# Reordered opening matmuls of the V block, a split state update in the SSD scan step, and a VectorE inverse root for the group norm

A Trainium2 kernel in Tile, reviewed for correctness before it was run.

## The reference

~~~python
import jax, jax.numpy as jnp
from jax import lax
import numpy as np
D_MODEL = 1024
BATCH = 1
SEQ = 1024
DEPTH = 1
GM_WIDTH = D_MODEL
GM_GROUPS = 8
GM_GROUP_DIM = GM_WIDTH // GM_GROUPS
GM_CHUNK = 128
SSM_D_INNER = 2 * D_MODEL
SSM_HEAD_DIM = 64
SSM_HEADS = SSM_D_INNER // SSM_HEAD_DIM
SSM_GROUPS = 8
SSM_HEADS_PER_GROUP = SSM_HEADS // SSM_GROUPS
SSM_STATE = 128
SSM_CONV = 4
SSM_CHUNK = 128
SSM_CONV_DIM = SSM_D_INNER + 2 * SSM_GROUPS * SSM_STATE
N_BRANCH = 2
SPLITS = (
    GM_WIDTH,
    2 * GM_WIDTH,
    3 * GM_WIDTH,
    3 * GM_WIDTH + SSM_D_INNER,
    3 * GM_WIDTH + SSM_D_INNER + SSM_CONV_DIM,
    3 * GM_WIDTH + SSM_D_INNER + SSM_CONV_DIM + SSM_HEADS,
    3 * GM_WIDTH + SSM_D_INNER + SSM_CONV_DIM + SSM_HEADS + D_MODEL,
)
N_IN = 3 * GM_WIDTH + SSM_D_INNER + SSM_CONV_DIM + SSM_HEADS + N_BRANCH * D_MODEL
EPS = 1e-6
kernel_name = "hybrid_gmlp_ssd_gated_merge"
def rms_norm(x, w):
    xf = x.astype(jnp.float32)
    y = xf * lax.rsqrt(jnp.mean(xf * xf, axis=-1, keepdims=True) + EPS)
    return (y * w.astype(jnp.float32)).astype(x.dtype)
def layer_norm(x, w, b):
    xf = x.astype(jnp.float32)
    mu = jnp.mean(xf, axis=-1, keepdims=True)
    var = jnp.mean(jnp.square(xf - mu), axis=-1, keepdims=True)
    y = (xf - mu) * lax.rsqrt(var + EPS)
    return (y * w.astype(jnp.float32) + b.astype(jnp.float32)).astype(x.dtype)
def spatial_gating(u, v, ln_w, ln_b, w_s, b_s):
    b, s, _ = v.shape
    v = layer_norm(v, ln_w, ln_b)
    v = v.reshape(b, s // GM_CHUNK, GM_CHUNK, GM_GROUPS, GM_GROUP_DIM)
    mask = jnp.tril(jnp.ones((GM_CHUNK, GM_CHUNK), dtype=bool))
    w = jnp.where(mask[None], w_s, jnp.zeros_like(w_s))
    mixed = jnp.einsum('gts,bnsgd->bntgd', w, v) + b_s.T[None, None, :, :, None]
    return u * mixed.reshape(b, s, GM_WIDTH)
def causal_depthwise_conv(x, w, bias):
    k, ch = w.shape
    out = lax.conv_general_dilated(
        x, w[:, None, :], window_strides=(1,), padding=[(k - 1, 0)],
        dimension_numbers=('NWC', 'WIO', 'NWC'), feature_group_count=ch)
    return out + bias
def segsum_exp(a):
    t = a.shape[-1]
    cs = jnp.cumsum(a, axis=-1)
    diff = cs[..., :, None] - cs[..., None, :]
    mask = jnp.tril(jnp.ones((t, t), dtype=bool))
    return jnp.exp(jnp.where(mask, diff, -jnp.inf))
def ssd_scan(x, dt, a, bmat, cmat):
    b, s, h, p = x.shape
    q = SSM_CHUNK
    nc = s // q
    g, r, n = SSM_GROUPS, SSM_HEADS_PER_GROUP, SSM_STATE
    xd = (x * dt[..., None]).reshape(b, nc, q, g, r, p)
    adt = jnp.moveaxis((dt * a).astype(jnp.float32).reshape(b, nc, q, g, r), 2, -1)
    a_cs = jnp.cumsum(adt, axis=-1)
    bc = bmat.reshape(b, nc, q, g, n)
    cc = cmat.reshape(b, nc, q, g, n)
    decay = segsum_exp(adt)
    cb = jnp.einsum('bclgn,bcsgn->bcgls', cc, bc)
    y_diag = jnp.einsum('bcgls,bcgrls,bcsgrp->bclgrp', cb, decay, xd)
    decay_to_end = jnp.exp(a_cs[..., -1:] - a_cs)
    chunk_states = jnp.einsum('bcsgn,bcgrs,bcsgrp->bcgrpn', bc, decay_to_end, xd).astype(jnp.float32)
    chunk_decay = jnp.exp(a_cs[..., -1])
    def step(state, inp):
        cs, cd = inp
        return state * cd[..., None, None] + cs, state
    init = jnp.zeros((b, g, r, p, n), jnp.float32)
    _, prev_states = lax.scan(step, init, (jnp.moveaxis(chunk_states, 1, 0), jnp.moveaxis(chunk_decay, 1, 0)))
    prev_states = jnp.moveaxis(prev_states, 0, 1)
    y_off = jnp.einsum('bclgn,bcgrpn,bcgrl->bclgrp', cc, prev_states, jnp.exp(a_cs))
    return (y_diag + y_off).reshape(b, s, h, p).astype(x.dtype)
def hybrid_layer(x, c, ada_w, ada_b, norm_w, w_in, gm_ln_w, gm_ln_b, gm_ws, gm_bs,
                 conv_w, conv_b, dt_bias, a_log, d_skip, ssm_norm_w, w_proj_a, w_proj_b, w_out):
    b, s, _ = x.shape
    mod = jax.nn.silu(c) @ ada_w + ada_b
    shift, scale, gate = jnp.split(mod, 3, axis=-1)
    h = rms_norm(x, norm_w) * (1 + scale[:, None, :]) + shift[:, None, :]
    proj = h @ w_in
    gm_u, gm_v, gm_z, ssm_z, xbc, dt_raw, g_a, g_b = jnp.split(proj, SPLITS, axis=-1)
    y_a = spatial_gating(jax.nn.gelu(gm_u), jax.nn.gelu(gm_v), gm_ln_w, gm_ln_b, gm_ws, gm_bs) * jax.nn.silu(gm_z)
    xbc = jax.nn.silu(causal_depthwise_conv(xbc, conv_w, conv_b))
    xs, bm, cm = jnp.split(xbc, (SSM_D_INNER, SSM_D_INNER + SSM_GROUPS * SSM_STATE), axis=-1)
    dt = jax.nn.softplus((dt_raw + dt_bias).astype(jnp.float32))
    a = -jnp.exp(a_log.astype(jnp.float32))
    xh = xs.reshape(b, s, SSM_HEADS, SSM_HEAD_DIM)
    y_b = ssd_scan(xh, dt, a, bm.reshape(b, s, SSM_GROUPS, SSM_STATE), cm.reshape(b, s, SSM_GROUPS, SSM_STATE))
    y_b = y_b + xh * d_skip[:, None]
    yz = (y_b.reshape(b, s, SSM_D_INNER) * jax.nn.silu(ssm_z)).reshape(b, s, SSM_GROUPS, SSM_D_INNER // SSM_GROUPS)
    y_b = rms_norm(yz, ssm_norm_w.reshape(SSM_GROUPS, -1)).reshape(b, s, SSM_D_INNER)
    merged = jax.nn.sigmoid(g_a) * (y_a @ w_proj_a) + jax.nn.sigmoid(g_b) * (y_b @ w_proj_b)
    return x + gate[:, None, :] * (merged @ w_out)
def setup_inputs(seed: int = 0) -> dict:
    key = jax.random.key(seed)
    ks = jax.random.split(key, 24)
    nrm = jax.random.normal
    L, D = DEPTH, D_MODEL
    dt0 = jnp.exp(jax.random.uniform(ks[10], (L, SSM_HEADS), minval=np.log(1e-3), maxval=np.log(1e-1)))
    return {
        "x": nrm(ks[0], (BATCH, SEQ, D), jnp.float32),
        "c": nrm(ks[1], (BATCH, D), jnp.float32),
        "ada_w": nrm(ks[2], (L, D, 3 * D), jnp.float32) * D ** -0.5,
        "ada_b": 0.01 * nrm(ks[3], (L, 3 * D), jnp.float32),
        "norm_w": 1.0 + 0.1 * nrm(ks[4], (L, D), jnp.float32),
        "w_in": nrm(ks[5], (L, D, N_IN), jnp.float32) * D ** -0.5,
        "gm_ln_w": 1.0 + 0.1 * nrm(ks[6], (L, GM_WIDTH), jnp.float32),
        "gm_ln_b": 0.01 * nrm(ks[7], (L, GM_WIDTH), jnp.float32),
        "gm_ws": nrm(ks[8], (L, GM_GROUPS, GM_CHUNK, GM_CHUNK), jnp.float32) * GM_CHUNK ** -0.5,
        "gm_bs": 1.0 + 0.1 * nrm(ks[9], (L, GM_GROUPS, GM_CHUNK), jnp.float32),
        "conv_w": nrm(ks[11], (L, SSM_CONV, SSM_CONV_DIM), jnp.float32) * SSM_CONV ** -0.5,
        "conv_b": 0.01 * nrm(ks[12], (L, SSM_CONV_DIM), jnp.float32),
        "dt_bias": dt0 + jnp.log(-jnp.expm1(-dt0)),
        "a_log": jnp.log(jax.random.uniform(ks[13], (L, SSM_HEADS), minval=1.0, maxval=16.0)),
        "d_skip": 1.0 + 0.1 * nrm(ks[14], (L, SSM_HEADS), jnp.float32),
        "ssm_norm_w": 1.0 + 0.1 * nrm(ks[15], (L, SSM_D_INNER), jnp.float32),
        "w_proj_a": nrm(ks[16], (L, GM_WIDTH, D), jnp.float32) * GM_WIDTH ** -0.5,
        "w_proj_b": nrm(ks[17], (L, SSM_D_INNER, D), jnp.float32) * SSM_D_INNER ** -0.5,
        "w_out": nrm(ks[18], (L, D, D), jnp.float32) * D ** -0.5,
        "final_norm_w": 1.0 + 0.1 * nrm(ks[19], (D,), jnp.float32),
    }
def reference(x, c, ada_w, ada_b, norm_w, w_in, gm_ln_w, gm_ln_b, gm_ws, gm_bs, conv_w, conv_b,
              dt_bias, a_log, d_skip, ssm_norm_w, w_proj_a, w_proj_b, w_out, final_norm_w):
    for i in range(DEPTH):
        x = hybrid_layer(x, c, ada_w[i], ada_b[i], norm_w[i], w_in[i], gm_ln_w[i], gm_ln_b[i],
                         gm_ws[i], gm_bs[i], conv_w[i], conv_b[i], dt_bias[i], a_log[i], d_skip[i],
                         ssm_norm_w[i], w_proj_a[i], w_proj_b[i], w_out[i])
    return rms_norm(x, final_norm_w)
_drawn_inputs = setup_inputs
def setup_inputs(seed=0):
    import zlib
    import numpy as np
    out = dict(_drawn_inputs(seed))
    spreads = {}
    factors = {'ada_b': 5.493,
     'gm_ln_w': 3.422,
     'gm_ln_b': 39.527,
     'conv_b': 24.003,
     'd_skip': 20.294,
     'gm_bs': 2.72}
    for name, (base, spread) in spreads.items():
        noise = np.random.default_rng([zlib.crc32(name.encode()), seed]).standard_normal(out[name].shape)
        drawn = base * np.exp(spread * noise) if base else spread * noise
        out[name] = __import__('jax').numpy.asarray(drawn.astype(out[name].dtype))
    for name, factor in factors.items():
        out[name] = (out[name] * factor).astype(out[name].dtype)
    return out
~~~

## The kernel before

This version passed the check below.

Parts that the change does not touch are left out, as marked.

~~~python
from contextlib import ExitStack
import concourse.bass as bass
import concourse.tile as tile
from concourse import mybir
from concourse._compat import with_exitstack
from concourse.masks import make_identity
F32 = mybir.dt.float32
F32R = mybir.dt.float32r
I32 = mybir.dt.int32
AF = mybir.ActivationFunctionType
ALU = mybir.AluOpType
PSUM = bass.MemoryType.PSUM
DRAM = bass.MemoryType.DRAM
P = 128
D = 1024
S = 1024
KT = D // P
NCH = S // P
NG = 8
HPG = 4
NH = 32
HD = 64
EPS = 1e-6
COL_U, COL_V, COL_ZG = 0, 1024, 2048
COL_Z = 3072
COL_XBC = 5120
COL_DT = 9216
COL_GA, COL_GB = 9248, 10272
# ... lines 29 to 35 left out
):
    nc = tc.nc
    V, A, G, PE = nc.vector, nc.scalar, nc.gpsimd, nc.tensor
# ... lines 39 to 42 left out
    dram = ctx.enter_context(tc.tile_pool(name="dram", bufs=1, space=DRAM))
    def dt_(shape, name):
        return dram.tile(shape, F32, name=name, tag=name)
# ... lines 46 to 54 left out
    wb_d = [dram.tile([P, 5, 2, 512], F32, name=f"wb_d{k}", tag=f"wb_d{k}") for k in range(KT)]
    s_d = [dt_([P, 4, 6, 256], f"s_d{g}") for g in range(NG)]
    const = ctx.enter_context(tc.tile_pool(name="const", bufs=1))
    def cst(shape, name, dt=F32):
        return const.tile(shape, dt, name=name, tag=name)
    edge = ctx.enter_context(tc.tile_pool(name="edge", bufs=1, side="right"))
    def edg(shape, name):
        return edge.tile(shape, F32, name=name, tag=name)
    pin = tc.keep_in_program_order
    def mm(acc, l, r, first=True, last=True):
        pin(PE.matmul(acc, l, r, start=first, stop=last))
    def tp(dst, src, idn):
# ... lines 67 to 107 left out
    hpool = tc.tile_pool(name="hpool", bufs=1, reuse_waits="tile")
    hp = hpool.__enter__()
    BN = ("b11", "t1", "t2", "b22", "t3", "b21", "t4")
    bop = {}
    for nm in BN:
        bop[nm] = [[hp.tile([P, 512], F32R, name=f"{nm}{v}{k}", tag=f"{nm}{v}{k}") for k in range(4)] for v in "hl"]
    KS = (0, 4, 1, 5, 2, 6, 3, 7)
    W0 = 256
    NB0 = 2
    ps0 = tc.tile_pool(name="ps0", bufs=1, space=PSUM)
    psum0 = ps0.__enter__()
    def ax(name, tag="pm"):
        return psum0.tile([P, 512], F32, name=name, tag=tag, bufs=2 if tag == "px" else 1)
# ... lines 121 to 125 left out
    w4pool = tc.tile_pool(name="w4pool", bufs=1, side="right", reuse_waits="tile")
    w4p = w4pool.__enter__()
    w4 = [w4p, 6]
    def wide(name, dt=F32):
        return w4[0].tile([P, S], dt, name=name, tag="w4", bufs=w4[1])
    with tc.tile_pool(name="p0", bufs=1, reuse_waits="tile") as p0:
# ... lines 132 to 134 left out
        accw = [psum0.tile([P, 1024], F32, name=f"acc{i}", tag=f"acc{i}") for i in range(NB0)]
        accs = [[t[:, 0:512], t[:, 512:1024]] for t in accw]
        xt = [p0.tile([P, D], F32, name=f"x{t}", tag=f"x{t}") for t in range(NCH)]
        aw, wk = {}, {}
        pms, mds, hhs = {}, {}, {}
        def aw_tile(n):
            return p0.tile([P, KT, 2, P], F32, name=f"aw{n}", tag="aw", bufs=2)
# ... lines 142 to 148 left out
        pk = p0.tile([P, P], F32, name="pk", tag="pk")
        V.memset(pk, 0.0)
        scz = p0.tile([P, KT, 32], F32, name="scz", tag="scz")
        V.memset(scz, 0.0)
        pkb = p0.tile([P, 2, P], F32, name="pkb", tag="pkb")
# ... lines 154 to 165 left out
        def load_w0(n):
            k = KS[n]
            raw = p0.tile([P, W0], F32, name=f"w0r{n}", tag="w0r", bufs=2)
            hi = p0.tile([P, W0], F32R, name=f"w0h{n}", tag="w0h", bufs=2)
            lo = p0.tile([P, W0], F32R, name=f"w0l{n}", tag="w0l", bufs=2)
# ... lines 171 to 185 left out
        wd = p0.tile([P, KT, NH], F32, name="wd", tag="wd")
# ... lines 187 to 203 left out
        def matvec(n):
# ... lines 205 to 209 left out
            row = p0.tile([P, 256], F32, name=f"row{n}", tag="row", bufs=2)
            pin(V.tensor_copy(row, pm[:, 0:256]) if n == 0 else A.copy(row, pm[:, 0:256]))
            mds[n] = row
        def modulation(n):
# ... lines 214 to 216 left out
            md = p0.tile([P, 2], F32, name=f"md{n}", tag="md", bufs=3)
# ... lines 218 to 289 left out
        sq0 = p0.tile([P, NCH], F32, name="sq0", tag="sq0")
        rs = p0.tile([P, NCH], F32, name="rs", tag="rs")
        junk = p0.tile([P, D], F32, name="junk", tag="junk")
# ... lines 293 to 375 left out
    wpool = tc.tile_pool(name="wpool", bufs=1, reuse_waits="tile")
    wp = wpool.__enter__()
    wspool = tc.tile_pool(name="wspool", bufs=1, reuse_waits="tile")
    wsp = wspool.__enter__()
    gmpool = tc.tile_pool(name="gmpool", bufs=1, side="right", reuse_waits="tile")
    gm = gmpool.__enter__()
    gxpool = tc.tile_pool(name="gxpool", bufs=1, side="right", reuse_waits="tile")
# ... lines 383 to 392 left out
    def bank(name):
        if pairs_done:
            pairs_done.append(name)
            if len(pairs_done) % 4 == 2:
                return psum.tile([P, 512], F32, name=name, tag="px", bufs=2)
        return psum.tile([P, 512], F32, name=name, tag="bk", bufs=6)
# ... lines 399 to 408 left out
    def wt(name, tag, bufs, dt=F32R):
        return (wsp if tag == "ws" else wp).tile([P, 512], dt, name=name, tag=tag, bufs=bufs)
    def pair_weights(name, c1, c2):
# ... lines 412 to 432 left out
        return ops
    def product(ps, l, bn, first=True):
        (lh, ll), (rh, rl) = l, bop[bn]
        for n, (lw, r) in enumerate(((lh, rh), (lh, rl), (ll, rh))):
# ... lines 437 to 441 left out
    def pair(name, ops, done1, done2, after=None, whole=False):
        keep = pin if name in first_c1 and not p2r else lambda i: i
        after = after or (lambda n: None)
        def out(f, *a):
            with tc.high_priority():
                keep(f(*a))
        def p2():
            pz = bank(f"z{name}")
            product(pz, ops["p2"], "b21")
            out(V.tensor_add, c1[:, 0:512], c1[:, 0:512], pz)
        px = psum.tile([P, 512], F32, name=f"x{name}", tag="px", bufs=2)
# ... lines 453 to 459 left out
        p5 = c2[:, 512:1024] if p2r else gm.tile([P, 512], F32, name=f"p5{name}", tag="p5")
# ... lines 461 to 493 left out
    bsb = gm.tile([P, D], F32, name="bsb", tag="bsb")
    first_c1 = {}
    wst = None
    bst = gx.tile([P, NCH, 2, 6], F32, name="bst", tag="bst")
    mv = gx.tile([P, NCH, 2], F32, name="mv", tag="mv")
    vr = gx.tile([P, 3, NCH], F32, name="vr", tag="vr")
# ... lines 500 to 576 left out
    def mix_weights2(wsn):
        nonlocal wst
        wst = gx.tile([P, NG, P], F32, name="wst", tag="wst")
# ... lines 580 to 595 left out
    def gate_part(ks):
# ... lines 597 to 605 left out
        if ks[-1] == KT - 1:
            gb = gm.tile([P, D], F32, name="gb", tag="bsb")
# ... lines 608 to 618 left out
    WO = {"b11": 0, "b21": 1, "b22": 2, "t3": 3, "t1": 4, "t4": 5, "t2": 6}
# ... lines 620 to 641 left out
    WB = {"p5": 0, "p7": 1, "p6": 2, "p3": 3, "p4": 4}
    quarters = [(k, j) for k in range(KT) for j in range(4)]
    wbr = {}
    def wb_load(i):
        k, j = quarters[i]
        wbr[i] = raw = pre.tile([P, 4, P], F32, name=f"wbr{i}", tag="wbr", bufs=2)
        for k0, t in ((k, raw[:, 0:4:3]), (k + KT, raw[:, 1:3])):
            load(t, w_proj_b[k0 * P : (k0 + 1) * P, :].rearrange("p (b j c) -> p j b c", b=2, j=4)[:, j])
    def wb_parts(i, name, at, n, t):
        hl = pre.tile([P, n, 2, P], F32R, name=f"{name}{i}", tag=name)
        A.copy(hl[:, :, 0], t)
        later(1, wb_low, i, hl, at, n, t)
    def wb_low(i, hl, at, n, t):
        k, j = quarters[i]
        V.tensor_sub(hl[:, :, 1], t, f32(hl[:, :, 0]))
# ... lines 657 to 671 left out
    def v_block():
        V_OPS = (("p1", "b11", "x"), ("p5", "t1", "y"), ("p6", "t2", "x"), ("p3", "b22", "y"), ("p7", "t3", "x"),
                 ("p2", "b21", "y"), ("p4", "t4", "x"))
        units = [(nm, k) for nm, _, _ in V_OPS for k in range(4)]
        kept, wops, pair_of = {}, {}, {}
        early = 6
        def quadrant(nm, k):
# ... lines 679 to 682 left out
        def loads(u):
            nm, k = units[u]
            live[0] += 2 if nm in ("p5", "p7") else 1
            pair_of[u] = [quadrant(q, k) for q in {"p1": ("11",), "p5": ("21", "22"), "p6": ("11",), "p3": ("12",),
                                                    "p7": ("11", "21"), "p2": ("12",), "p4": ("22",)}[nm]]
        def operands(u):
            nm, k = units[u]
            q = pair_of.pop(u)
            keep = pin if u < early else lambda i: i
            t = q[-1]
            if nm == "p5":
                keep(V.tensor_add(t, q[0], t))
                kept[k] = t
            elif nm == "p6":
                t = kept[k]
                keep(V.tensor_sub(t, t, q[0]))
            elif nm == "p3":
                t = kept.pop(k)
                keep(V.tensor_sub(t, q[0], t))
            elif nm == "p7":
                keep(V.tensor_sub(t, q[0], t))
            hi, lo = wt(f"{nm}v{k}h", "wh", 8), wt(f"{nm}v{k}l", "wl", 8)
            keep(A.copy(hi, t))
            keep(V.tensor_sub(lo, t, f32(hi)))
            wops[u] = hi, lo
            live[0] -= {"p1": 1, "p5": 1, "p6": 1, "p3": 2, "p7": 2, "p2": 1, "p4": 1}[nm]
            ahead()
        live, loaded = [0], [0]
        def ahead():
            while loaded[0] < len(units) and live[0] + (2 if units[loaded[0]][0] in ("p5", "p7") else 1) <= 8:
                loads(loaded[0])
                loaded[0] += 1
        LEAD = 3
# ... lines 716 to 722 left out
        ps = {"x": [psum.tile([P, 512], F32, name=f"vx{j}", tag="px", bufs=2) for j in range(2)]}
        ps["x"] += [bank(f"vx{j}") for j in (2, 3)]
        res = {}
        def result(nm):
# ... lines 727 to 735 left out
                store(v_d[4 * c : 4 * c + 4].rearrange("g p q -> p g q")[:, :, (rows + j) * P : (rows + j + 1) * P],
                      w[:, j * 512 : (j + 1) * 512].rearrange("p (g q) -> p g q", g=4))
        def emptied(nm):
            with tc.high_priority():
                for j in range(4):
                    b = ps["x" if nm in ("p1", "p6", "p7", "p4") else "y"][j]
                    if nm in ("p1", "p5", "p6", "p4"):
                        to = {"p1": "c11", "p5": "c22", "p6": "c12", "p4": "c21"}[nm]
                        if j == 0:
                            result(to)
                        A.copy(part(to, j), b)
                    else:
                        to = {"p3": "c12", "p7": "c22", "p2": "c11"}[nm]
                        V.tensor_add(part(to, j), part(to, j), b)
            if nm in ("p3", "p7", "p2", "p4"):
                for i in range(2):
                    later(1 + i, finished, to, i)
        for u, (nm, k) in enumerate(units):
            _, bn, pn = V_OPS[u // 4]
            if u == 4:
                ps["y"] = [bank(f"vy{j}") for j in range(4)]
            (bh, bl), (wh, wl) = (bop[bn][v][k] for v in range(2)), wops[u]
            terms = list(enumerate(((bh, wh), (bl, wh), (bh, wl))))
            for j, (n, (l, r)) in [(j, t) for t in terms for j in range(4)] if u < 2 else [(j, t) for j in range(4) for t in terms]:
                js = slice(j * P, (j + 1) * P)
                pin(PE.matmul(ps[pn][j], l[:, js], r, start=nm in ("p1", "p5", "p2") and n + k == 0,
                              stop=n == 2 and k == 3, skip_group_check=nm not in ("p1", "p5", "p2")))
            wops.pop(u)
            if u == 0:
                operands(2)
                last_split("t2")
            elif u == 1:
                operands(3)
                last_split("t3")
            elif u == 2:
                last_split("t4")
                operands(4)
            if u > 1 and u + LEAD < len(units):
                operands(u + LEAD)
            if k == 3:
                emptied(nm)
                if nm == "p3":
                    ps["y"] = [bank(f"vz{j}") for j in range(4)]
            run_tasks()
    def v_stats():
        for ch in range(NCH):
            V.bn_aggr(mv[:, ch, :], bst[:, ch])
        V.tensor_scalar_add(vr[:, 0, :], mv[:, :, 1], EPS)
        rsqrt(vr[:, 1, :], vr[:, 0, :], vr[:, 2, :])
        V.scalar_tensor_tensor(vr[:, 2, :], mv[:, :, 0], -1.0, vr[:, 1, :], op0=ALU.mult, op1=ALU.mult)
    vns = {}
    def mix_load(g):
        vns[g] = vn = wide(f"vm{g}")
        load(vn, v_d[g])
        for ch in range(NCH):
            cs = slice(ch * P, (ch + 1) * P)
            A.activation(vn[:, cs], vn[:, cs], AF.Identity, scale=vr[:, 1, ch : ch + 1], bias=vr[:, 2, ch : ch + 1])
    def mix(g):
        vn = vns.pop(g)
        ya = wide(f"ya{g}")
        gs = slice(g * P, (g + 1) * P)
        for q in range(2):
            pm = bank(f"mix{g}_{q}")
# ... lines 799 to 801 left out
            V.scalar_tensor_tensor(
                ya[:, q * 512 : (q + 1) * 512].rearrange("p (a b) -> p a b", a=4),
                pm.rearrange("p (a b) -> p a b", a=4), lnw[:, g : g + 1],
                bsb[:, gs].unsqueeze(1).to_broadcast([P, 4, P]), op0=ALU.mult, op1=ALU.add)
        vns[g] = ya
    def zg_done(g):
# ... lines 808 to 817 left out
    def conv_done(i, g, r):
        def done(cc):
            ac = wide(f"ac{i}")
            A.activation(ac, cc, AF.Identity, scale=conv_wt[:, 3, i : i + 1], bias=conv_bt[:, i : i + 1])
            for s in (1, 2, 3):
                V.scalar_tensor_tensor(ac[:, s:], cc[:, : S - s], conv_wt[:, 3 - s, i : i + 1], ac[:, s:],
                                       op0=ALU.mult, op1=ALU.add)
            A.activation(ac, ac, AF.Silu)
            store(s_d[g][:, :, r, :], ac.rearrange("p (s t) -> p s t", s=4))
# ... lines 827 to 840 left out
    convs = []
    for g in range(NG):
        convs.append((f"cb{g}", COL_XBC + (24 + g) * P, COL_XBC + (16 + g) * P,
                      conv_done(24 + g, g, 0), conv_done(16 + g, g, 1), None))
        convs.append((f"x{g}", COL_XBC + 2 * g * P, COL_XBC + (2 * g + 1) * P,
                      conv_done(2 * g, g, 2), conv_done(2 * g + 1, g, 3), None))
    light = []
    for g in range(NG):
        light.append((f"z{g}", COL_Z + 2 * g * P, COL_Z + (2 * g + 1) * P, z_done(g, 0), z_done(g, 1), None))
    gpairs = []
    for i in range(2, 16, 2):
        gpairs.append((f"g{i}", gcol(i), gcol(i + 1), gate_done(i), gate_done(i + 1), None))
    for g in range(NG):
        jobs.append(convs.pop(0))
        jobs.append((f"uz{g}", COL_ZG + g * P, COL_U + g * P, zg_done(g), u_done(g), g))
# ... lines 856 to 860 left out
    tail = gpairs[5:]
    def fac(t, g, s):
        return t.rearrange("p (c h) -> p c h", h=NH)[:, 2 * s : 2 * s + 2, HPG * g : HPG * (g + 1)]
    NSET = 5
    nstep = [0]
    class Group:
        def __init__(self, g):
            self.g, self.pre, self.st, self.yz, self.y = g, {}, None, {}, {}
        def fetch(self, s):
            g, nm = self.g, f"{self.g}_{s}"
# ... lines 871 to 873 left out
            dcy = pool.tile([P, HPG, 2, P], F32, name=f"dcy{nm}", tag="dcy", bufs=b)
            load(dcy.rearrange("p h i l -> p (h i l)"),
                 acs_d[g, s].rearrange("h t -> (h t)").unsqueeze(0).to_broadcast([P, HPG * 256]))
            sl = pool.tile([P, 6, 256], F32, name=f"sl{nm}", tag="sl", bufs=b)
            load(sl, s_d[g][:, s])
            if n < 2:
                ea = p2r.tile([P, 2, 256], F32, name=f"ea{nm}", tag="ea", bufs=2)
# ... lines 881 to 883 left out
        def decay(self, s):
            g = self.g
            sl, dcy, ea = self.pre[s]
            for hh in range(2):
                A.activation(ea[hh * HD : (hh + 1) * HD],
                             dcy.rearrange("p (j e) i l -> p e j (i l)", e=2)[hh * HD : (hh + 1) * HD, hh], AF.Exp)
            d8 = dcy.rearrange("p h i l -> p (h i) l")
            G.affine_select(out=d8, in_=d8, compare_op=ALU.is_ge, fill=-1e30, base=0,
                            pattern=[[0, 2 * HPG], [1, P]], channel_multiplier=-1)
            sub = fac(nacs, g, s)
            for i in range(2):
                for h in range(HPG):
                    A.activation(dcy[:, h, i, :], dcy[:, h, i, :], AF.Exp, bias=sub[:, i, h : h + 1])
        def prep(self, s):
# ... lines 898 to 900 left out
            for i in range(2):
                tsl = slice(i * P, (i + 1) * P)
                mm(pc[:, i * P : (i + 1) * P], sl[:, 1, tsl], sl[:, 0, tsl])
                tp(pc[:, 256 + i * P : 256 + (i + 1) * P], sl[:, 1, tsl], ident)
                tp(px[:, i * 256 : i * 256 + P], sl[:, 2, tsl], ident)
                tp(px[:, i * 256 + P : i * 256 + 256], sl[:, 3, tsl], ident)
            keep = pin if s or g > 1 else lambda i: i
            x4 = px.rearrange("p (i h w) -> p i h w", i=2, h=HPG)
            xs = []
            d3 = dcy.rearrange("p h i l -> p h (i l)")
            keep(V.tensor_tensor(d3, d3, pc[:, 0:256].unsqueeze(1).to_broadcast([P, HPG, 256]), op=ALU.mult))
            bn = p2x.tile([P, 256], F32, name=f"bn{nm}", tag="bn", bufs=2)
            keep(V.tensor_copy(bn, pc[:, 256:512]))
            for v, f in (("xd", dthq), ("xe", dde)):
                t = p2x.tile([P, 512], F32, name=f"{v}{nm}", tag=v, bufs=3)
                keep(V.tensor_tensor(t.rearrange("p (i h w) -> p i h w", i=2, h=HPG), x4,
                                     fac(f, g, s).unsqueeze(3).to_broadcast([P, 2, HPG, HD]), op=ALU.mult))
                xs.append(t)
            self.pre[s] = (sl, dcy, bn, xs[0], xs[1], ea)
        def front(self, s):
            g, nm = self.g, f"{self.g}_{s}"
            sl, dcy, bn, xd, xe, ea = self.pre[s]
            v3 = lambda t: t.rearrange("p (h w) -> p h w", h=HPG)
            yi = bank(f"yi{nm}")
            for i in range(2):
                for h in range(HPG):
                    j, hh = h // 2, h % 2
                    mm(yi[hh * HD : (hh + 1) * HD, j * 256 + i * P : j * 256 + (i + 1) * P],
                       xd[:, i * 256 + h * HD : i * 256 + (h + 1) * HD], dcy[:, h, i, :])
            sp = bank(f"sp{nm}")
            last = s == NCH // 2 - 1
            for i in range(1 if last else 2):
                mm(sp[:, i * 256 : (i + 1) * 256], bn[:, i * P : (i + 1) * P], xe[:, i * 256 : (i + 1) * 256])
            mid, *ends = state(g % 2)
            if s == 0:
                pin(V.tensor_copy(mid, sp[:, 0:256]))
            else:
                pin(V.tensor_add(mid, mid, sp[:, 0:256]))
            self.sts = [self.st, mid]
            self.st = ends[s % 2]
            if not last:
                pin(G.tensor_mul(v3(self.st), v3(mid), fac(cd, g, s)[:, 1].unsqueeze(2).to_broadcast([P, HPG, HD])))
            self.y1 = y1 = turn(y1_r, f"y1{nm}", F32).rearrange("p (j t) -> p j t", j=2)
            for j in range(2):
                pin(V.scalar_tensor_tensor(y1[:, j], sl[:, 2 + j], dskt[:, 2 * g + j : 2 * g + j + 1],
                                           yi[:, j * 256 : (j + 1) * 256], op0=ALU.mult, op1=ALU.add))
            if not last:
                pin(V.tensor_add(self.st, self.st, sp[:, 256:512]))
        def back(self, s):
            sl = self.pre[s][0]
            yn = bank(f"yn{self.g}_{s}")
            for i in range(2):
                if self.sts[i] is not None:
                    for j in range(2):
                        mm(yn[:, j * 256 + i * P : j * 256 + (i + 1) * P], self.sts[i][:, j * P : (j + 1) * P],
                           sl[:, 0, i * P : (i + 1) * P])
            if s < NCH // 2 - 1:
                mid = state(self.g % 2)[0].rearrange("p (h w) -> p h w", h=HPG)
                pin(G.tensor_mul(mid, self.st.rearrange("p (h w) -> p h w", h=HPG),
                                 fac(cd, self.g, s + 1)[:, 0].unsqueeze(2).to_broadcast([P, HPG, HD])))
            self.evacuate(s, self.y1, yn)
            if s % 2:
                self.post(s // 2)
        def evacuate(self, s, y1, yn):
            g, nm = self.g, f"{self.g}_{s}"
            sl, ea = self.pre[s][0], self.pre[s][5]
            if s % 2 == 0:
                self.yz[s // 2] = p2r.tile([P, 2, 512], F32, name=f"yz{nm}", tag="w4", bufs=4)
            yz = self.yz[s // 2][:, :, (s % 2) * 256 : (s % 2 + 1) * 256]
            m = turn(ym_r, f"ym{nm}", F32).rearrange("p (j t) -> p j t", j=2)
            t0 = 0 if s else P
            pin(V.tensor_tensor(m[:, :, t0:], yn.rearrange("p (j l) -> p j l", j=2)[:, :, t0:], ea[:, :, t0:], op=ALU.mult))
            pin(G.tensor_add(y1[:, :, t0:], y1[:, :, t0:], m[:, :, t0:]))
            pin(G.tensor_mul(yz, y1, sl[:, 4:6]))
        def post(self, q):
            g = self.g
            for j in range(2):
                store(yb_d[2 * g + j][:, q * 512 : (q + 1) * 512], self.yz[q][:, j])
            yz = self.yz[q]
            if g < NG - 2 or q == 0:
                later(8, self.squares, yz, [yz[:, j] for j in range(2)])
                later(17, self.post2, q, [yz[:, 0]])
            else:
                self.late = [turn(r, f"sq{g}", F32) for r in (y1_r, ym_r)]
                with tc.high_priority():
                    for j in range(2):
                        A.activation(self.late[j], yz[:, j], AF.Square)
        def squares(self, yz, sq):
            for j in range(2):
                A.activation(sq[j], yz[:, j], AF.Square)
            G.tensor_add(sq[0], sq[0], sq[1])
        def post2(self, q, sq):
            g = self.g
            pq = rows_bank[0](f"pq{g}_{q}")
            for i in range(4):
                for j, t in enumerate(sq):
                    mm(pq[:, i : i + 1], t[:, i * P : (i + 1) * P], ones[:, 0:1], j == 0, j == len(sq) - 1)
            with tc.high_priority():
                V.tensor_scalar(ssq[:, g * NCH + q * 4 : g * NCH + q * 4 + 4], pq[:, 0:4], 1.0 / 256, EPS,
                                op0=ALU.mult, op1=ALU.add)
            if q == 1:
                c8 = slice(g * NCH, (g + 1) * NCH)
                G.tensor_tensor(ssq[:, c8], ssq[:, c8], nhalf, op=ALU.pow)
                if g < NG - 2:
                    later(8, self.post3)
        def post3(self):
            g = self.g
            pr = rows_bank[0](f"pr{g}")
            tp(pr[0:NCH, 0:P], ssq[:, g * NCH : (g + 1) * NCH], ident)
            row = (cwt, tri)[g % 2][0:NCH, :]
            V.tensor_copy(row, pr[0:NCH, 0:P])
            store(rs_d[g].rearrange("o (c p) -> (o c) p", p=P), row)
    groups = [Group(g) for g in range(NG)]
    rows_bank = [bank]
    order = [(2 * r + j, s) for r in range(NG // 2) for s in range(4) for j in range(2)]
    done_f, done_d = [0], [0]
    def fetch(n):
        while done_f[0] < min(n, len(order)):
            g, s = order[done_f[0]]
            groups[g].fetch(s)
            done_f[0] += 1
    def decays(n):
        while done_d[0] < min(n, len(order)):
            g, s = order[done_d[0]]
            groups[g].decay(s)
            done_d[0] += 1
    def start_ssd():
        fetch(2)
        for n in range(2):
            later(3 + 5 * n, decays, n + 1)
            g, s = order[n]
            later(13 + n, groups[g].prep, s)
    def stats():
        v_stats()
# ... lines 1035 to 1041 left out
    def take(name, tag=None, dt=F32R):
        return hp.tile([P, 512], dt, name=name, tag=tag or room.pop(0))
    def ring(n):
        return [room.pop(0) for _ in range(n)], [0]
    def turn(r, name, dt=F32R):
        tags, at = r
        at[0] += 1
        return take(name, tags[(at[0] - 1) % len(tags)], dt)
    def ya_load(k):
        ya_tags[k] = tags = [room.pop(0) for _ in range(4)]
        yh, yl = ([take(f"y{v}{k}{i}", tags[2 * n + i]) for i in range(2)] for n, v in enumerate("hl"))
        for i in range(2):
            load(f32(yl[i]), ya_d[k][:, i * 512 : (i + 1) * 512])
# ... lines 1055 to 1069 left out
    def wa_block(dd):
        was[dd] = []
        for i, wr in enumerate(war.pop(dd)):
            wh, wl = turn(wah_r[0], f"wah{dd}_{i}"), turn(wal_r[0], f"wal{dd}_{i}")
            A.copy(wh, wr)
            if dd == 0:
                V.tensor_sub(wl, wr, f32(wh))
            else:
                lows.append((wl, wr, wh))
            was[dd].append((wh, wl))
    def beside(n):
        if n == 0:
            ya_load(0)
            ya_load(1)
        elif n == 1:
            for r, c in ((war_r, 2), (wah_r, 2), (wal_r, 2)):
                r.append(ring(c))
            wa_load(0)
            more = [room.pop(0) for _ in range(2)]
            room.extend(more)
        elif n < 5:
            ya_load(2 * n - 2)
            ya_load(2 * n - 1)
# ... lines 1093 to 1100 left out
    NPRE = 16
    pre = None
    p2r = ps1 = psum = None
    def open_banks():
        nonlocal ps1, psum
        ps0.__exit__(None, None, None)
        ps1 = tc.tile_pool(name="ps1", bufs=1, space=PSUM, reuse_waits="tile")
# ... lines 1108 to 1110 left out
    for n, (name, _, _, d1, d2, g) in enumerate(todo):
        if n == 0:
            later(5, stats)
        if n == NPRE:
            gxpool.__exit__(None, None, None)
            prepool = tc.tile_pool(name="prepool", bufs=1, side="right", reuse_waits="tile")
# ... lines 1117 to 1120 left out
        if n == len(jobs):
# ... lines 1122 to 1126 left out
            p2rpool = tc.tile_pool(name="p2r", bufs=1, side="right", reuse_waits="tile")
# ... lines 1128 to 1132 left out
        if n + 2 == len(todo):
            wspool.__exit__(None, None, None)
            p2xpool = tc.tile_pool(name="p2x", bufs=1, side="right", reuse_waits="tile")
            p2x = p2xpool.__enter__()
            start_ssd()
        if g is not None:
            later(1 if g else 3, mix, g)
            if g + 1 < NG:
                later(7, mix_load, g + 1)
        if n + 1 == len(todo):
            pair(name, ops, lambda t: held.append((d1, t)), lambda t: held.append((d2, t)), beside, True)
        else:
            pair(name, ops, d1, d2, None, n == len(jobs) - 1)
        ops = nxt
    wpool.__exit__(None, None, None)
    p2qpool = tc.tile_pool(name="p2q", bufs=1, side="right", reuse_waits="tile")
    p2q = p2qpool.__enter__()
    def proj_a():
        for dd in range(KT):
# ... lines 1152 to 1159 left out
            for k in range(KT):
                wh, wl = was[dd][k // 4]
                yh, yl = yas[k]
                ks = slice(k % 4 * P, (k % 4 + 1) * P)
                for n, (lw, r) in enumerate(((wh, yh), (wh, yl), (wl, yh))):
                    for h in range(2):
                        mm(pms[h], lw[:, ks], r[h], k + n == 0, k == KT - 1 and n == 2)
                    yield
                if k == 1 and dd + 1 < KT:
                    wa_block(dd + 1)
                elif k in (3, 4) and lows:
                    wl, wr, wh = lows.pop(0)
                    pin(V.tensor_sub(wl, wr, f32(wh)))
            keep = pin if dd == KT - 1 else lambda i: i
            for h in range(2):
                keep(V.scalar_tensor_tensor(ths[h], ths[h], 1.0, pms[h], op0=ALU.add, op1=ALU.mult))
            for h in range(2):
                keep(nc.scalar.dma_start(mt_d[dd][:, h * 512 : (h + 1) * 512], ths[h]))
# ... lines 1178 to 1181 left out
    st2 = hp.tile([P, 512], F32, name="st2", tag=st_tag)
    sts = [st2[:, 0:256], st2[:, 256:512]]
    sts += [pool.tile([P, 256], F32, name=f"st{n}", tag="st", bufs=2) for pool in (p2x, p2q) for n in range(2)]
    def state(n):
        return sts[n], sts[2 + n], sts[4 + n]
    fetch(4)
# ... lines 1188 to 1198 left out
    fill = proj_a()
    left = [3 * KT * KT]
    def draw(n):
        for _ in range(n):
            left[0] -= next(fill, 1) is None
    def item(f, s):
        with tc.high_priority():
            f(s)
        run_tasks()
    def step(n, *fs):
        for f in fs:
            item(getattr(groups[order[n][0]], f), order[n][1])
    draw(6)
    for n in range(2):
        step(n, "front")
        draw(10)
    for n in range(len(order)):
        if n > 1:
            step(n, "front")
            draw(6 if n == 2 else 4 + n % 2)
        step(n, "back")
        if n == 1:
            draw(4)
        if n + 2 < len(order):
            step(n + 2, "prep")
        fetch(n + 6)
        decays(n + 4)
    while tasks:
        draw(2)
        run_tasks()
    room.extend(ea_r[0] + [st_tag])
    room.extend(tag for k in range(KT - 2) for tag in ya_tags[k])
    draw(left[0] - 5)
    def banks(name, c, n=4):
        return [psb.tile([P, 512], F32, name=f"{name}{j}", tag=f"b{c}{j}") for j in range(n)]
    big_r = [0]
    def big(name, dt=F32):
        pool, tag, b = ((p2r, "dcy", 2), (p2q, "dcy", 3), (p2q, "dcy", 3), (p2q, "dcy", 3), (p2r, "w4", 4),
                        (p2r, "w4", 4), (p2r, "dcy", 2), (p2r, "w4", 4), (p2r, "w4", 4))[big_r[0] % 9]
        big_r[0] += 1
        return pool.tile([P, S], dt, name=name, tag=tag, bufs=b)
    tags_of = {}
    def slot_tile(name, dt=F32):
        tag = room.pop(0)
        t = hp.tile([P, 512], dt, name=name, tag=tag)
# ... lines 1244 to 1248 left out
    def gate_slot(name):
# ... lines 1250 to 1252 left out
        return pool.tile([P, 512], F32, name=name, tag=tag, bufs=b)
    first, rest = room[:3], room[10:21]
    del room[10:21], room[:3]
    rb_r, bh_r, bl_r = (([first[n]] + [rest.pop(0) for _ in range(c)], [0]) for n, c in enumerate((3, 4, 4)))
    yt, rbs = {}, {}
    def y_load(n, h):
        hs = slice(h * 512, (h + 1) * 512)
        if n % 2 == 0:
            rbs[n // 2, h] = rb = turn(rb_r, f"rb{n}_{h}", F32)
            load(rb, rs_d[n // 2][:, hs].to_broadcast([P, 512]))
        yt[n, h] = t = slot_tile(f"yn{n}_{h}")
        load(t, yb_d[n][:, hs])
    def y_norm(n, h):
        t = yt[n, h]
        V.scalar_tensor_tensor(t, t, snw[:, n : n + 1], rbs[n // 2, h], op0=ALU.mult, op1=ALU.mult)
    units = [(nm, k) for nm in ("p1", "p3", "p6", "p5", "p7", "p2", "p4") for k in range(KT)]
    aops, bops, raws = {}, {}, {}
    fresh = {"p1": (0, 0), "p3": (KT, 1), "p6": (0, 1), "p2": (KT, 0)}
    def loads(u):
        nm, k = units[u]
        if nm in fresh:
            n, h = fresh[nm]
# ... lines 1275 to 1278 left out
        else:
            raws[u] = raw = gate_slot(f"{nm}r{k}") if nm == "p1" else slot_tile(f"{nm}r{k}")
            n = k if nm == "p1" else KT + k
            load(raw, w_proj_b[n * P : (n + 1) * P, 0:512])
    def operands(u):
        nm, k = units[u]
        if nm in fresh:
            n, h = fresh[nm]
            y_norm(n + k, h)
        b11, b12 = yt[k, 0], yt.get((k, 1))
        b21, b22 = yt.get((KT + k, 0)), yt.get((KT + k, 1))
        t = {"p1": b11, "p2": b21, "p5": b12, "p3": b22, "p6": b22, "p7": b11, "p4": b21}[nm]
        if nm == "p6":
            V.tensor_sub(b12, b12, b11)
            V.tensor_sub(b22, b22, b12)
        elif nm == "p7":
            V.tensor_sub(b11, b22, b11)
        hi, lo = turn(bh_r, f"{nm}bh{k}"), turn(bl_r, f"{nm}bl{k}")
        keep = pin if u < 4 else lambda i: i
        keep(A.copy(hi, t))
        keep(V.tensor_sub(lo, t, f32(hi)))
        bops[u] = hi, lo
        if nm not in WB:
            a, raw = aops[u], raws.pop(u)
            keep(A.copy(a[:, 0], raw))
            keep(V.tensor_sub(a[:, 1], raw, f32(a[:, 0])))
        if nm == "p5":
            give(f"yn{k}_1")
        elif nm == "p7":
            give(f"yn{k}_0")
        elif nm == "p2":
            give(f"p2r{k}")
            V.tensor_sub(b21, b21, b22)
            give(f"yn{KT + k}_1")
        elif nm == "p4":
            give(f"yn{KT + k}_0")
    def multiply(u, ps):
        nm, k = units[u]
        first = nm in ("p1", "p5", "p2", "p3")
        a, (bh, bl) = aops.pop(u), bops.pop(u)
# ... lines 1319 to 1331 left out
    def place(name):
        if not places and m_sl:
            pool, b = m_sl.pop(0)
            t = pool.tile([P, 3, 512], F32R, name=f"m{name}", tag="sl", bufs=b)
# ... lines 1336 to 1343 left out
    GATES = {"p5": (0, 1), "p7": (4, 1), "p2": (0, 0), "p4": (4, 0)}
    raw, opa, opb, freed = {}, {}, {}, {}
    def split(nm, j, last=True):
        t, name = raw.pop((nm, j)) if last else raw[nm, j]
        hi, lo = place(f"{nm}h{j}"), place(f"{nm}l{j}")
# ... lines 1349 to 1389 left out
    LEAD, LOAD = 4, 6
# ... lines 1391 to 1404 left out
    ps3 = tc.tile_pool(name="ps3", bufs=1, space=PSUM, reuse_waits="tile")
# ... lines 1406 to 1408 left out
    BESIDE = [(j // 2, wo_load, ("b11", j)) for j in range(4)] + [(2 + j, wo_load, ("t1", j)) for j in range(4)]
    BESIDE += [(2 + j, wo_split, ("b11", j)) for j in range(4)]
    BESIDE += [(3 + j, row_load, (j,)) for j in range(5)] + [(j + 4, split, ("s1", j - 1)) for j in (1, 3)]
    for u, (nm, k) in enumerate(units):
        if k == 0:
            if nm == "p1":
                psy = banks("yp3", "y", 3)
                psx = banks("x", "x")
                psy += [psb.tile([P, 512], F32, name="yp33", tag="by3")]
# ... lines 1418 to 1463 left out
    def inv_root(n, w, other=None):
# ... lines 1465 to 1479 left out
        return y
    def out_products(ps, nm, bn, j, t, cs, first):
        tsl = slice(t * P, (t + 1) * P)
        (ah, al), (bh, bl) = opa[nm, j], [p[0] for p in opb[bn, j]]
        for n, (a, b) in enumerate(((ah, bh), (ah, bl), (al, bh))):
            pin(PE.matmul(ps, a[:, tsl], b[:, cs], start=first and n + j == 0, stop=n == 2 and j == 3,
                          skip_group_check=not first))
    def used(nm, bn, j):
        for p in freed.pop((nm, j)) + opb.pop((bn, j)):
            leave(p)
    def collect(t, c, ps, done):
        cs = slice(c * 512, (c + 1) * 512)
        r = rows[t]
# ... lines 1493 to 1512 left out
    PRODUCTS = (("a11", "b11", "x", True, 0, 0, False), ("s1", "t1", "y", True, 4, 1, False),
# ... lines 1514 to 1517 left out
    LOADS = {"a11": ("t2",), "s1": ("t3",), "s2": ("t4", "b22"), "s3": ("b21",)}
    SPLITS = {"a11": ("t1",), "s1": ("t2",), "s2": ("t3",), "s3": ("t4", "b22"), "a22": ("b21",)}
# ... lines 1520 to 1582 left out
_INS = ["x", "c", "ada_w", "ada_b", "norm_w", "w_in", "gm_ln_w", "gm_ln_b", "gm_ws", "gm_bs", "conv_w", "conv_b",
        "dt_bias", "a_log", "d_skip", "ssm_norm_w", "w_proj_a", "w_proj_b", "w_out", "final_norm_w"]
_OUTS = [((1, 1024, 1024), "float32")]
def kernel(**inputs):
# ... lines 1587 to 1593 left out
    for name in _INS:
        a = _np.ascontiguousarray(inputs[name])
        arrays[f"in_{name}_dram"] = a
        args.append(nc.dram_tensor(f"in_{name}_dram", a.shape, _mybir.dt.from_np(a.dtype), kind="ExternalInput").ap())
    for i, (shape, dtype) in enumerate(_OUTS):
        dt = _mybir.dt.from_np(_np.dtype(dtype))
        args.append(nc.dram_tensor(f"out_{i}_dram", shape, dt, kind="ExternalOutput").ap())
# ... lines 1601 to 1606 left out
~~~

## The change

The change shortens three waits. The V block opens with the products of its first two units that need only two PSUM banks and the high weight parts, leaving the other two banks and the low parts more time to become ready. In the SSD scan, the end-of-step state update and the next decay multiply move out of `front` and `back` into a `close` step after `back`, so the output path is served first. The group norm's inverse root moves from a GpSimd `pow` to a pinned VectorE bit-trick seed with three Newton steps, using existing small tiles as scratch.

~~~diff
--- before.py
+++ after.py
@@ -753,15 +753,21 @@
         for u, (nm, k) in enumerate(units):
             _, bn, pn = V_OPS[u // 4]
             if u == 4:
                 ps["y"] = [bank(f"vy{j}") for j in range(4)]
-            (bh, bl), (wh, wl) = (bop[bn][v][k] for v in range(2)), wops[u]
-            terms = list(enumerate(((bh, wh), (bl, wh), (bh, wl))))
-            for j, (n, (l, r)) in [(j, t) for t in terms for j in range(4)] if u < 2 else [(j, t) for j in range(4) for t in terms]:
-                js = slice(j * P, (j + 1) * P)
-                pin(PE.matmul(ps[pn][j], l[:, js], r, start=nm in ("p1", "p5", "p2") and n + k == 0,
+            at = [(u, n, j) for j in range(4) for n in range(3)]
+            if u == 0:
+                ends = [(0, 2, 0), (0, 2, 1)] + [(0, n, j) for j in (2, 3) for n in range(3)]
+                at = [(i, n, j) for i in range(2) for n in range(2) for j in range(2)] + ends
+            elif u == 1:
+                at = [(1, 2, 0), (1, 2, 1)] + [(1, n, j) for j in (2, 3) for n in range(3)]
+            for i, n, j in at:
+                (bh, bl), (wh, wl) = (bop[bn][v][units[i][1]] for v in range(2)), wops[i]
+                l, r = ((bh, wh), (bl, wh), (bh, wl))[n]
+                pin(PE.matmul(ps[pn][j], l[:, j * P : (j + 1) * P], r, start=nm in ("p1", "p5", "p2") and n + units[i][1] == 0,
                               stop=n == 2 and k == 3, skip_group_check=nm not in ("p1", "p5", "p2")))
-            wops.pop(u)
+            if u:
+                wops.pop(u)
             if u == 0:
                 operands(2)
                 last_split("t2")
             elif u == 1:
@@ -943,22 +949,24 @@
             self.y1 = y1 = turn(y1_r, f"y1{nm}", F32).rearrange("p (j t) -> p j t", j=2)
             for j in range(2):
                 pin(V.scalar_tensor_tensor(y1[:, j], sl[:, 2 + j], dskt[:, 2 * g + j : 2 * g + j + 1],
                                            yi[:, j * 256 : (j + 1) * 256], op0=ALU.mult, op1=ALU.add))
-            if not last:
-                pin(V.tensor_add(self.st, self.st, sp[:, 256:512]))
+            self.sp = sp
+        def close(self, s):
+            if s == NCH // 2 - 1:
+                return
+            v3 = lambda t: t.rearrange("p (h w) -> p h w", h=HPG)
+            mid = state(self.g % 2)[0]
+            pin(V.tensor_add(self.st, self.st, self.sp[:, 256:512]))
+            pin(G.tensor_mul(v3(mid), v3(self.st), fac(cd, self.g, s + 1)[:, 0].unsqueeze(2).to_broadcast([P, HPG, HD])))
         def back(self, s):
             sl = self.pre[s][0]
             yn = bank(f"yn{self.g}_{s}")
             for i in range(2):
                 if self.sts[i] is not None:
                     for j in range(2):
                         mm(yn[:, j * 256 + i * P : j * 256 + (i + 1) * P], self.sts[i][:, j * P : (j + 1) * P],
                            sl[:, 0, i * P : (i + 1) * P])
-            if s < NCH // 2 - 1:
-                mid = state(self.g % 2)[0].rearrange("p (h w) -> p h w", h=HPG)
-                pin(G.tensor_mul(mid, self.st.rearrange("p (h w) -> p h w", h=HPG),
-                                 fac(cd, self.g, s + 1)[:, 0].unsqueeze(2).to_broadcast([P, HPG, HD])))
             self.evacuate(s, self.y1, yn)
             if s % 2:
                 self.post(s // 2)
         def evacuate(self, s, y1, yn):
@@ -994,14 +1002,18 @@
             pq = rows_bank[0](f"pq{g}_{q}")
             for i in range(4):
                 for j, t in enumerate(sq):
                     mm(pq[:, i : i + 1], t[:, i * P : (i + 1) * P], ones[:, 0:1], j == 0, j == len(sq) - 1)
-            with tc.high_priority():
-                V.tensor_scalar(ssq[:, g * NCH + q * 4 : g * NCH + q * 4 + 4], pq[:, 0:4], 1.0 / 256, EPS,
-                                op0=ALU.mult, op1=ALU.add)
+            pin(V.tensor_scalar(ssq[:, g * NCH + q * 4 : g * NCH + q * 4 + 4], pq[:, 0:4], 1.0 / 256, EPS,
+                                op0=ALU.mult, op1=ALU.add))
             if q == 1:
-                c8 = slice(g * NCH, (g + 1) * NCH)
-                G.tensor_tensor(ssq[:, c8], ssq[:, c8], nhalf, op=ALU.pow)
+                t, v = (ssq[:, n % NG * NCH : (n % NG + 1) * NCH] for n in (g, g + 2))
+                pin(V.tensor_scalar(sc.bitcast(I32), t.bitcast(I32), -0.5, float(0x5F3759DF), op0=ALU.mult, op1=ALU.add))
+                pin(V.tensor_scalar_mul(v, t, -0.5))
+                for n in range(3):
+                    pin(V.tensor_mul(t, sc, sc))
+                    pin(V.tensor_mul(t, t, v))
+                    pin(V.scalar_tensor_tensor(t if n == 2 else sc, t, 1.5, sc, op0=ALU.add, op1=ALU.mult))
                 if g < NG - 2:
                     later(8, self.post3)
         def post3(self):
             g = self.g
@@ -1216,8 +1228,10 @@
         if n > 1:
             step(n, "front")
             draw(6 if n == 2 else 4 + n % 2)
         step(n, "back")
+        with tc.high_priority():
+            groups[order[n][0]].close(order[n][1])
         if n == 1:
             draw(4)
         if n + 2 < len(order):
             step(n + 2, "prep")
~~~

## The check

The check is the build for the chip, then a run in the instruction-level simulator with its race detector on. The run must end, and the outputs must be finite and agree with the reference within bounds. The ways it can end:

A. it passes
B. a data race: two accesses to the same memory (SBUF, PSUM or DRAM) that nothing orders, a PSUM bank conflict among them
C. a semaphore race: a wait that different increments can meet, or an increment or clear that is not ordered with a wait and can change what the wait sees
D. deadlock or hang: instructions wait on each other for ever, whether the build finds the cycle, the simulator stops, or the run times out
E. NaN or inf turns up in an output or on the way
F. wrong values: finite, but they differ from the reference by more than the check allows
G. a read of memory that was never written or still holds another tile's data, or an access out of bounds
H. the build refuses the kernel: no space, an operand or instruction that the hardware rules do not allow, or a check of the builder such as low-precision accumulation
I. the chip stops the program with an error

## The review, before the run

**V block, coverage.** At `u == 0` the list issues units 0 and 1, terms 0 and 1, banks 0 and 1 (8 matmuls). It then issues `(0,2,0)`, `(0,2,1)` and three terms each for banks 2 and 3 of unit 0. At `u == 1` it issues `(1,2,0)`, `(1,2,1)` and banks 2 and 3. That is 16 + 8 = 24 products, each (unit, term, bank) once. For `u >= 2` the order equals the old one.

**V block, accumulation.** `start` holds only for `n + units[i][1] == 0`, so in the two reordered trips only for unit 0, term 0. That product comes first in each of the four banks, and each bank is its own tile. The Trainium skill's PSUM page says a starting matmul clears the written bits of its whole bank, and here nothing precedes it in the group. `stop` needs `k == 3`, so neither reordered trip sets it.

**V block, operands.** `wops[1]` must exist at `u == 0`. The loop itself first calls `operands(2)`, so 0 and 1 are made before it. `wops[0]` stays in the dictionary, but no later trip reads that key. "wh" and "wl" have 8 slots.

**Scan state.** `front(s)` leaves `sts = [previous end, mid]` and sets `st = mid * cd`. `back(s)` multiplies with both `sts`. `close(s)` then adds `sp[:, 256:512]` into `ends[s % 2]` and overwrites `mid`. `back(s)` reads `ends[(s-1) % 2]`, a different tile, and its read of `mid` is traced before the overwrite. The same group's next `front` is trip n+2, after `close` of trip n. The first two fronts run before the loop on separate groups. At s = 3 `close` returns, as the old guards did.

**PSUM slots.** `sp` now lives until `close`. The longest case is the opening: `yi0, sp0, yi1, sp1, yn0`, then `close(0)`; `sp1` stays through `pc2, px2, yn1`. In code order at most three scan tiles are live together, plus two projection accumulators if these share the tags. That is 5, against "bk" 6 and "px" 2. If `sp` lands on "px", the next "px" allocation is four `bank` calls later and there are two slots. All pins follow code order, so no cycle forms.

**Engine order.** VectorE order is y1, the `yn` product, then the `st` add. GpSimd order is the `st` multiply, y1 add, yz multiply, then the `mid` multiply. Each dependency points backwards, and Tile supplies the semaphores.

**Inverse root, scratch.** `v` is the column range of group g+2, which would destroy sums already written there. Group g's last post comes at trip n and group g+2's first at n+4. Each trip runs tasks three times and both delays are 17, so `post2(g, 1)` precedes `post2(g+2, 0)` by about 12 task rounds. `close` adds no `run_tasks`, so these counts hold. For g = 6 and 7 the scratch is groups 0 and 1, whose `post3` ran long before. `v` is fully written before it is read, and both halves of the next group's columns are rewritten later.

**Inverse root, numerics.** The integer seed is computed in fp32, as the skill's VectorE page states for integer operands. Rounding near 1e9 costs about 64 to 128 units of bit pattern, negligible beside the seed's 3.4% error. Three Newton steps reach fp32 accuracy. `v = -0.5 * x` is saved before `t` is overwritten, and `(t + 1.5) * sc` has the right sign. EPS keeps x positive.

**Least trusted.** `sc` is defined in omitted lines. It must be an fp32 tile of eight columns, alive after phase 0 and unused afterwards. A `[P, KT]` constant such as silu(c) fits: KT = NCH = 8. Its probable last reader, `gate_part`, allocates from `gm`, which appears to give way before the scan opens. A wrong shape would be refused at build, and a live constant would give wrong values. The reuse of `cwt` and `tri` as rows in `post3` shows the same habit with dead constants.

A 0.86, B 0.01, C 0.005, D 0.03, E 0.005, F 0.04, G 0.01, H 0.035, I 0.005

Forecast: A

## The result

The version passed the check.

## An earlier try

An earlier version of this change deadlocked:

~~~text
DeadlockException: Deadlock detected!
Tile wah4_1_9653 (needed by I-9655, InstTensorCopy from kernel.py::1086) is waiting for a slot of tag 't1h3' of pool 'hpool' (bufs=1); all of that tag's slots are held by wah2_1_8838.
Tile pq1_0_9347 (needed by I-9348, InstMatmult from kernel.py::65) is waiting for a slot of tag 'px' of pool 'ps1' (bufs=2); all of that tag's slots are held by pma2_1_9089, sp2_0_9305.
Tile dcy2_3_9434 (needed by I-9435, InstDMACopy from kernel.py::71) is waiting for a slot of tag 'dcy' of pool 'p2q' (bufs=3); all of that tag's slots are held by dcy2_2_9278, dcy3_0_9035, dcy3_2_9358.
If the tiles on a line above must be live at the same time, raise bufs= for their tag or give some of them another tag.
  line 1615, in kernel: with _tile.TileContext(nc, schedule_with_timeline_sim=True) as tc:
~~~

From that version to this one:

~~~diff
--- before.py
+++ after.py
@@ -1223,24 +1223,24 @@
     draw(6)
     for n in range(2):
         step(n, "front")
         draw(10)
     for n in range(len(order)):
         if n > 1:
             step(n, "front")
             draw(6 if n == 2 else 4 + n % 2)
         step(n, "back")
+        with tc.high_priority():
+            groups[order[n][0]].close(order[n][1])
         if n == 1:
             draw(4)
         if n + 2 < len(order):
             step(n + 2, "prep")
-        with tc.high_priority():
-            groups[order[n][0]].close(order[n][1])
         fetch(n + 6)
         decays(n + 4)
     while tasks:
         draw(2)
         run_tasks()
     room.extend(ea_r[0] + [st_tag])
     room.extend(tag for k in range(KT - 2) for tag in ya_tags[k])
     draw(left[0] - 5)
     def banks(name, c, n=4):
~~~

## Which parts matter

Each of these was run through the same check:

- the change without its part at lines 757 to 763 (from `(bh, bl), (wh, wl) = (bop[bn][v][k] for v in range(2)), wops[u]`) of the kernel before: passed the check
- the change without its part at lines 957 to 960 (from `if s < NCH // 2 - 1:`) of the kernel before: passed the check

## Why

**Scan banks, the place an earlier try decides.** That try differs only in where `close` stands: after `step(n + 2, "prep")` instead of before it. It deadlocked.

`order` gives trip 8 the pair (2, 0), so `sp2_0` is first written in that trip's `front`. `post` for (1, 1) runs in `back` of trip 3 and queues `later(17, self.post2, q, [yz[:, 0]])`. Counting one `run_tasks` per `step`, that `back` is call 1 and its `prep` call 2. Trips 4 to 7 give calls 3 to 14, and trip 8 gives 15, 16 and 17. So `pq1_0` falls in the tasks after trip 8's `prep`. The body of `later` is not printed, but the tool fits: tile numbers run `dcy2_2` 9278 (the fetch ending trip 7), `sp2_0` 9305, `pq1_0` 9347, `dcy3_2` 9358 (the fetch ending trip 8).

The tag fits too. `bank` gives "px" on every fourth call. After `sp2_0` come `yn2_0`, the two banks of `prep` (their lines are not printed), then `pq1_0`, which is the fourth.

**The cycle.** In code order the holders `pma2_1` and `sp2_0` come first, then the waiter `pq1_0`. The draws add up to 63 by trip 8. Each `dd` takes 24, so accumulator 2 is open with 9 draws left, and its remaining pinned matmuls come after `pq1_0`. It cannot give up its slot.

In the earlier try the last reader of `sp2_0`, `pin(V.tensor_add(self.st, self.st, self.sp[:, 256:512]))`, also came after `pq1_0`. It was pinned on VectorE behind `pin(V.tensor_scalar(ssq[...` of the same `post2`, which reads `pq1_0`. So `pq1_0` waited for `sp2_0`, whose release waited for `pq1_0`. The waits of `wah4_1` and `dcy2_3` fall later in code order (`dcy2_3` is in trip 9's fetch, `wah4_1` in `dd` 3) and read as consequences.

**Why this version holds.** `close` now follows `back` and the tasks run after it. Inside the loop, in the trips where `close` reads `sp`, at most `yn` and one newly opened accumulator pair stand between the two. By the task count the `pr` bank of a `post3` can come before `close` too, but in trips with s = 3, where `close` returns at once. That is at most three calls, so the fourth falls after the last read of `sp`. By the same count every in-loop `post2` runs in the tasks of a `prep`, after `close`. The opening, with two fronts before the first `back`, has more calls in between, and only the run vouches for it.

**State values.** `back` reads `self.sts`, and `close` afterwards rewrites `mid` from `self.st`. A run that kept the old multiply in `back` also passed. There `mid` first receives a product of the unfinished `st`, nothing reads it, and `close` overwrites it whole. Swapping the add and the multiply in `close` would leave half a step out of the state (not run).

**V block.** The 16 and 8 products cover each (unit, term, bank) once, and `start` is set only on the first product in each bank. A run with the old order passed too, so correctness does not depend on the new one. Placing `(0, 1, j)` before `(0, 0, j)` would let the starting matmul discard a sum (not run).

**Inverse root.** `v` borrows the columns of group g+2. By the task count, `post2(0, 1)` runs in trip 11 and `post2(2, 0)` in trip 15, so the scratch is dead before it is wanted. Saving `v` before the loop reuses `t` keeps x available.

**Not settled.** The lines for `sc`, `later`, the accumulators and the "px" counter's starting value are not printed. The margin of error in the root is not shown either.

## On a chip

The seed's integer arithmetic passes through fp32, as the VectorE skill page says of integer operands; how the chip rounds on the way back to int32 is not shown, though three Newton steps leave room for a slightly different seed. Whether the reordering saves time on the chip rests on nothing shown.

## The review in hindsight

The forecast was right, and the V block coverage, the state order and the scratch timing are borne out. The slot argument was weaker than its conclusion. "If `sp` lands on "px", the next "px" allocation is four `bank` calls later and there are two slots" treats the slot beside `sp` as free. The earlier try shows an open projection accumulator holding it, so the real margin is that `close` comes before the fourth call.

"All pins follow code order, so no cycle forms" does not follow. In the earlier try the pins followed code order too, and that order was itself the cycle, because the releasing read stood behind the waiter's. The count of "5, against "bk" 6 and "px" 2" also added up tags that are allotted separately. The opening list of calls left out the accumulator pair that the second `draw(10)` starts (draw 25 of 26), though the live count after it added two accumulators. "Least trusted" went to `sc`, while the position of `close` deserved it.

## What to carry to other kernels

When a change moves the last read of a PSUM tile later, list every allocation on that same tag between its first write and the new last read, queued tasks included. Count slots per tag, and subtract those held by accumulations that stay open across the stretch. If no slot of the tag is left and the releasing read is pinned behind an instruction that needs the next tile of the tag, program order is the deadlock, as the earlier try showed; moving that read ahead of the allocation cured it.
